# A change to a kernel

A Trainium2 kernel in Tile. Each change is traced through the code before it is run; then its result is given, and at the end why.

## The inputs

From the reference program:

~~~python
D_MODEL = 1024
BATCH = 1
SEQ = 256
DEPTH = 2
GRID_W = 64
CTX_LEN = 256
HEAD_DIM = 64
MIX_HEADS = D_MODEL // HEAD_DIM
A_Q_HEADS = MIX_HEADS // 2
A_KV_HEADS = A_Q_HEADS // 4
B_Q_HEADS = MIX_HEADS - A_Q_HEADS
B_KV_HEADS = B_Q_HEADS // 4
WINDOW = 128
BLOCK = 128
NA_ROWS = 8
NA_COLS = 16
NA_QCOLS = 16
NA_KCOLS = NA_QCOLS + NA_COLS
C_HEADS = D_MODEL // (2 * HEAD_DIM)
C_V_DIM = 2 * HEAD_DIM
D_FF = 4 * D_MODEL
ROPE_THETA = 10000.0
EPS = 1e-6
A_QW = A_Q_HEADS * HEAD_DIM
A_KVW = A_KV_HEADS * HEAD_DIM
B_QW = B_Q_HEADS * HEAD_DIM
B_KVW = B_KV_HEADS * HEAD_DIM
EVEN_WIDTHS = (A_QW, A_KVW, A_KVW, B_QW, B_KVW, B_KVW)
EVEN_IN = A_QW + 2 * A_KVW + B_QW + 2 * B_KVW
EVEN_OUT = A_QW + B_QW
C_QKW = C_HEADS * 2 * HEAD_DIM
C_VW = C_HEADS * C_V_DIM
ODD_IN = 2 * C_QKW + C_VW
MLA_HEADS = D_MODEL // 2 // HEAD_DIM
MLA_NOPE = 64
MLA_ROPE = 32
MLA_QK = MLA_NOPE + MLA_ROPE
MLA_V = HEAD_DIM
Q_LORA = 3 * D_MODEL // 8
KV_LORA = D_MODEL // 4
Q_BLOCK = 128
def setup_inputs(seed=0):
    out = dict(first_inputs(seed))
    for name, value in second_inputs(seed + 1).items():
        if name != "x":
            out[name + "_2"] = value
    return out
def setup_inputs(seed=0):
    import zlib
    import numpy as np
    out = dict(_drawn_inputs(seed))
    spreads = {}
    factors = {'norm1_g': 3.989,
     'a_sink': 8.0,
     'b_rpb': 8.0,
     'lam_q1': 8.0,
     'subln_g': 3.911,
     'attn_norm_2': 4.921,
     'g_cq_2': 8.0,
     'g_ckv_2': 8.0,
     'g_mla_q_2': 8.0,
     'g_mla_k_2': 8.0,
     'g_dil_q_2': 8.0,
     'g_dil_k_2': 8.0,
     'ffn_norm_2': 2.846,
     'conv_b_2': 5.841}
    for name, (base, spread) in spreads.items():
        noise = np.random.default_rng([zlib.crc32(name.encode()), seed]).standard_normal(out[name].shape)
        drawn = base * np.exp(spread * noise) if base else spread * noise
        out[name] = jnp.asarray(drawn.astype(out[name].dtype))
    for name, factor in factors.items():
        out[name] = (out[name] * factor).astype(out[name].dtype)
    return out
~~~

## The kernel

This version passes the check below. Parts that the changes do not touch are left out, as marked.

~~~python
import math
import numpy as np
import concourse.bass as bass
import concourse.tile as tile
from concourse import mybir
F32 = mybir.dt.float32
F32R = mybir.dt.float32r
BF16 = mybir.dt.bfloat16
I32 = mybir.dt.int32
AF = mybir.ActivationFunctionType
OP = mybir.AluOpType
AX = mybir.AxisListType
PSUM = bass.MemoryType.PSUM
DRAM = bass.MemoryType.DRAM
P = 128
D = 1024
NT = 256
KD = D // P
# ... lines 19 to 21 left out
EPS = 1e-6
# ... lines 23 to 25 left out
MLA_SCALE = 96 ** -0.5
# ... lines 27 to 31 left out
def shape_constants():
    p = np.arange(P)[:, None]
    parts = {}
# ... lines 35 to 50 left out
    where, at = {}, 0
# ... lines 52 to 58 left out
             + ((rel % 16 == 0) & (np.abs(rel) <= 1024)))
    logc = np.where(count > 0, -np.log(np.maximum(count, 1)), BIG)
# ... lines 61 to 66 stand in the diff
        self.n = 0
        self.flip = 0
    def name(self, s):
        self.n += 1
        return f"{s}_{self.n}"
    def unit(self, tag, shape=(P, 512), dtype=F32):
        t = self.pu.tile([P, 512], dtype, tag=tag, name=self.name(tag), bufs=self.bufs[tag])
        if len(shape) == 3:
            return t[:, :shape[1] * shape[2]].rearrange("p (a b) -> p a b", a=shape[1])
        return t[:, :shape[1]]
    def ps(self, tag):
        return self.pp.tile([P, 512], F32, tag=tag, name=self.name(tag), bufs=self.banks[tag])
    def small(self, w, dtype=F32):
        return self.psm.tile([P, 8], dtype, tag="sm", name=self.name("sm"))[:, :w]
    def load(self, src, shape):
        _, k, c = shape
        t = self.pw.tile([P, 2048], F32, tag="raw", name=self.name("raw"))
# ... lines 84 to 86 left out
    def weights(self, src, k, c):
        nc = self.nc
        raw, rt = self.load(src, (P, k, c))
        res = []
# ... lines 91 to 99 left out
    def weights_cols(self, src):
        raw, _ = self.load(src, (P, KD, 256))
        res = []
        for f in range(2):
            hi, lo = (v.rearrange("p (k c) -> p k c", k=KD) for v in self.hilo())
            self.split(raw[:, :, f * P:(f + 1) * P], hi, lo)
            res.append((hi, lo))
        return res
    def hilo(self):
        return (self.ph.tile([P, 1024], F32R, tag="hi", name=self.name("hi")),
                self.pl.tile([P, 1024], F32R, tag="lo", name=self.name("lo")))
    def mm3(self, out, lhs, rhs, first, last):
        (lh, ll), (rh, rl) = lhs, rhs
        mm = self.nc.tensor.matmul
        mm(out, lh, rh, start=first, stop=False)
        mm(out, lh, rl, start=False, stop=False)
        mm(out, ll, rh, start=False, stop=last)
    def setup(self):
# ... lines 118 to 124 left out
        self.ident = self.c["ident"]
        va = self.unit("e")
        self.va_rows = {}
        at = 0
# ... lines 129 to 145 left out
        self.cx = [self.pc.tile([P, D], F32, name=f"cx{t}") for t in range(2)]
# ... lines 147 to 149 left out
        ps = self.ps("t")
        nc.tensor.transpose(ps[:, :at], va[:at, :P], self.ident[:at, :at])
        self.va = self.pc.tile([P, P], F32, name="va")
        nc.vector.tensor_copy(self.va[:, :at], ps[:, :at])
        self.mhalf = self.pc.tile([P, 8], F32, name="mhalf")
# ... lines 155 to 157 left out
        cc = self.va[:, 0:16]
        e = self.unit("e")[:, :16]
        nc.scalar.activation(e, cc, AF.Exp, scale=-1.0)
# ... lines 161 to 171 left out
        self.ada = {}
        self.gate = {}
    def col(self, name, k):
        a = self.va_rows[name] + k
        return self.va[:, a:a + 1]
    def rsqrt(self, out, ss, n):
        w = out.shape[1]
        t = self.small(w)
        self.nc.vector.tensor_scalar(t, ss, 1.0 / n, EPS, op0=OP.mult, op1=OP.add)
        self.nc.gpsimd.tensor_tensor(out, t, self.mhalf[:, :w], op=OP.pow)
    def ada_chunk(self, layer, j, bank="y"):
        nc, i = self.nc, self.i
# ... lines 184 to 190 stand in the diff
        for k in range(8):
            g = k % 4
# ... lines 193 to 197 left out
        kind, half = divmod(j, 2)
        if kind in (2, 5):
            for s in range(2):
# ... lines 201 to 206 left out
                self.gate[layer, kind, s, half] = g
            return
        pt = self.ps(bank)
        for q in range(4):
            nc.tensor.transpose(pt[:, q * P:(q + 1) * P], ev[:, q * P:(q + 1) * P], self.ident)
        if half == 0:
            self.ada[layer, kind] = self.pc.tile([P, 8, 2], F32, name=self.name("ada"))
# ... lines 214 to 269 stand in the diff
        if gate is None:
            nc.vector.tensor_tensor(dst[:, cols], ps, dst[:, cols], op=OP.add)
            return
# ... lines 273 to 279 stand in the diff
            for s, dst in streams:
                for t in range(2):
                    ts = slice(t * P, t * P + P)
                    ps = self.ps("y")
                    for k in range(KD):
# ... lines 285 to 312 stand in the diff
                return (ps, (aT[f][0][:, ts], aT[f][1][:, ts]), (wd[f][0][:, c], wd[f][1][:, c]))
            if g < ng - 1:
                for f in range(4):
                    for t in range(2):
                        for h in range(2):
                            self.mm3(*down(y[t][h], f, t, h), g == 0 and f == 0, False)
            else:
                for t in range(2):
                    for h in range(2):
# ... lines 322 to 327 stand in the diff
                        ps = self.ps("t")
                        for f in range(4):
                            self.mm3(*down(ps, f, 2 + t, h), f == 0, f == 3)
# ... lines 331 to 337 stand in the diff
        cos = self.c["rcos"].rearrange("p (t c) -> p t c", t=2)[:, t, None, :].to_broadcast([P, nh, 64])
        sin = self.c["rsin"].rearrange("p (t g r c) -> p t g r c", t=2, g=2, r=2)[:, t]
        s4 = ps.rearrange("p (h g r c) -> p h g r c", g=2, r=2, c=16)
        u = self.unit("e")[:, :nh * 64]
        u4 = u.rearrange("p (h g r c) -> p h g r c", g=2, r=2, c=16)
        nc.vector.tensor_tensor(dst.rearrange("p (h c) -> p h c", c=64), ps.rearrange("p (h c) -> p h c", c=64), cos,
                                op=OP.mult)
        for g in range(2):
            for r in range(2):
                nc.vector.tensor_tensor(u4[:, :, g, r, :], s4[:, :, g, 1 - r, :],
                                        sin[:, g, r, None, :].to_broadcast([P, nh, 16]), op=OP.mult)
        nc.gpsimd.tensor_tensor(dst, dst, u, op=OP.add)
    def split_T(self, srcs, scale=None, rows=P, tag="qk"):
        nc = self.nc
        ps = self.ps("t")
        n = len(srcs) * P
        if n > 256:
            hi, lo = self.unit(tag, dtype=F32R), self.unit(tag, dtype=F32R)
        else:
            u = self.unit(tag, (P, 2, 256), F32R)
            hi, lo = u[:, 0], u[:, 1]
        for t, s in enumerate(srcs):
            nc.tensor.transpose(ps[:rows, t * P:(t + 1) * P], s, self.ident)
        self.split(ps[:rows, :n], hi[:rows, :n], lo[:rows, :n], scale)
        return hi[:rows, :n], lo[:rows, :n]
    def split(self, src, hi, lo, scale=None):
        nc = self.nc
        if scale is None:
            nc.scalar.activation(hi, src, AF.Copy)
            nc.vector.tensor_tensor(lo, src, hi.bitcast(F32), op=OP.subtract)
        else:
            nc.scalar.activation(hi, src, AF.Copy, scale=scale)
            nc.vector.scalar_tensor_tensor(lo, src, scale, hi.bitcast(F32), op0=OP.mult, op1=OP.subtract)
# ... lines 371 to 373 left out
        mm(ps, qh[qs], kh[ks], start=True, stop=False)
        mm(ps, qh[qs], kl[ks], start=False, stop=False)
        mm(ps, ql[qs], kh[ks], start=False, stop=True)
    def biased(self, dst, ps, bias, off, m, nk, init=BIG):
# ... lines 378 to 382 left out
        self.nc.vector.tensor_tensor_reduce(dst, ps, b, 1.0, init, op0=OP.add, op1=OP.min, accum_out=m)
    def exp(self, dst, src, m, d):
        self.nc.scalar.activation(dst, src, AF.Exp, bias=m, scale=-1.0, accum_out=d)
    def with_sink(self, m, d, sink):
        t = self.small(m.shape[1])
        self.nc.scalar.activation(t, m, AF.Exp, bias=sink)
# ... lines 389 to 391 left out
        ps = self.ps("t")
        for k, b in enumerate(blocks):
            nc.tensor.transpose(ps[:, k * P:(k + 1) * P], b, self.ident)
        pt = self.unit("pt")
# ... lines 396 to 398 left out
    def square_unit(self, q, k, rows, ks, bias=None, sink=None, scale=None):
        nc = self.nc
        ps = self.ps("s")
        p3 = ps.rearrange("p (t k) -> p t k", t=2)
# ... lines 403 to 420 left out
    def long_unit(self, q, k, rows, qt, bias, sink=None):
        nc = self.nc
        ps = self.ps("s")
# ... lines 424 to 434 left out
        for kt in range(nk):
# ... lines 436 to 439 left out
    def even_bias(self, h):
        nc = self.nc
        full = self.pbias.tile([P, 640], F32, tag="bias", name=self.name("bias"))
        nc.gpsimd.memset(full[:, 384:], 0.0)
        raw = full[:, :384].rearrange("p (m c) -> p m c", m=6)
# ... lines 445 to 449 left out
        mask = self.c["nmask"][:, None, :].to_broadcast([P, 6, 64])
        nc.vector.scalar_tensor_tensor(raw, raw, -1.0, mask, op0=OP.mult, op1=OP.add)
# ... lines 452 to 462 stand in the diff
        sink = self.pc.tile([P, 2, 8], F32, name="sink")
        s = i["a_sink"]
        nc.scalar.dma_start(sink[:, 0, :], bass.AP(tensor=s.tensor, offset=s.offset, ap=[[0, P], [1, 8]]))
# ... lines 466 to 472 stand in the diff
                elif t < 2 and c == 1:
                    self.rope1(u[:, :P], ps[:, :P], t, 2)
                    nc.scalar.activation(u[:, P:], ps[:, P:], AF.Copy)
                else:
                    nc.scalar.activation(u, ps, AF.Copy)
# ... lines 478 to 481 left out
        kT, qT, bias = {}, {}, {}
        def prep(n):
            part, hp = divmod(n, 4)
            q0, k0 = (0, 512) if part == 0 else (768, 1280)
            if hp % 2 == 0:
                g = hp // 2
                ks = []
                for t in range(4):
                    u = self.yp.tile([P, 128], F32, tag="kd", name=self.name("kd"), bufs=4).rearrange("p (a b) -> p a b", a=2)
                    nc.gpsimd.tensor_copy(u, cols(t, k0 + g * 64, k0 + g * 64 + 64)[:, None, :].to_broadcast([P, 2, 64]))
                    ks.append(u.rearrange("p a b -> p (a b)"))
                kT[part, g] = self.split_T(ks, tag="kT")
            qT[n] = self.split_T([cols(t, q0 + hp * P, q0 + hp * P + P) for t in range(4)], -MIX_SCALE)
            if part == 1:
                bias[n] = [self.even_bias(hp * 2 + half) for half in range(2)]
        oT = [[], []]
        def heads(n):
# ... lines 499 to 512 left out
            hi, lo = self.unit("xT", (P, 2, 256), F32R), self.unit("xT", (P, 2, 256), F32R)
# ... lines 514 to 519 left out
        fill = {1: ((0, 6),), 2: ((0, 7), (0, 8)), 3: ((0, 9), (0, 4)), 4: ((0, 5), (1, 2)), 5: ((1, 3), (1, 0)), 6: ((1, 1),)}
        for n in range(8):
            if n == 3:
                chunk(2)
            if n < 7:
                prep(n + 1)
# ... lines 526 to 544 stand in the diff
        e = self.small(2)
        nc.vector.tensor_reduce(e, pr, axis=AX.X, op=OP.add)
        nc.scalar.activation(e, e, AF.Exp)
        self.nlam = self.pc.tile([P, 1], F32, name="nlam")
        nc.vector.tensor_tensor(self.nlam, e[:, 1:2], e[:, 0:1], op=OP.subtract)
        nc.vector.tensor_scalar(self.nlam, self.nlam, -LAM_INIT, None, op0=OP.add)
# ... lines 551 to 571 stand in the diff
            u = qk[g]
            qT[h] = self.split_T([u[t][:, 0, c] for t in range(2)], -MIX_SCALE)
            kT[h] = self.split_T([u[0][:, 1, c], u[1][:, 1, c], u[2][:, 0, c], u[2][:, 1, c]], tag="kT")
        po = {}
        def head(h):
            g, c = h // 2, slice(h % 2 * P, h % 2 * P + P)
            if h % 2 == 0:
                po[g] = self.ps("o")
            p3 = po[g].rearrange("p (t c) -> p t c", t=2)
# ... lines 581 to 600 left out
        def finish(g):
            sq, ss, r = self.unit("e"), self.small(4), self.small(4)
            p3 = po[g].rearrange("p (n c) -> p n c", n=4)
# ... lines 604 to 614 left out
            hi, lo = self.unit("xT", (P, 2, 256), F32R), self.unit("xT", (P, 2, 256), F32R)
# ... lines 616 to 619 left out
        for h in range(8):
            if h % 2 == 0 and h < 6:
                group(h // 2 + 1)
            if h < 7:
                prep(h + 1)
            head(h)
            if 1 < h < 5:
                self.ada_chunk(1, 2 * h)
# ... lines 628 to 670 stand in the diff
        magic = 1.5 * 2.0 ** 23
        nc.vector.tensor_scalar(n, ang, float(np.float32(1 / (2 * math.pi))), magic, op0=OP.mult, op1=OP.add)
        nc.vector.tensor_scalar(n, n, -magic, None, op0=OP.add)
# ... lines 674 to 685 left out
        nc.vector.tensor_scalar(ab, ab, -1.0, math.pi / 2, op0=OP.mult, op1=OP.add)
# ... lines 687 to 689 left out
        self.msin = self.pc.tile([P, 2, 2, 16], F32, name="msin")
        a3, b3 = ang.rearrange("p (t c) -> p t c", t=2), ab.rearrange("p (t c) -> p t c", t=2)
# ... lines 692 to 705 stand in the diff
        s = scr[:]
        rows = self.pdram.tile([P, 4096], F32, name="rows")
# ... lines 708 to 712 left out
        raw = self.pbias.tile([P, 640], F32, tag="bias", name=self.name("bias"))[:, :384]
        s = self.rows[:]
        nc.scalar.dma_start(raw, bass.AP(tensor=s.tensor, offset=s.offset + h * 512 + P, ap=[[4095, P], [1, 384]]))
        return raw
    def head_norm(self, dst, src, nh, w, eng=None):
        nc = self.nc
        sq, ss, r = self.unit("e"), self.small(nh), self.small(nh)
        s3 = sq[:, :nh * w].rearrange("p (h c) -> p h c", h=nh)
        nc.scalar.activation(s3, src, AF.Square)
        nc.vector.tensor_reduce(ss, s3, axis=AX.X, op=OP.add)
        self.rsqrt(r, ss, w)
        nc.vector.tensor_tensor(dst, src, r[:, :, None].to_broadcast([P, nh, w]), op=OP.mult)
# ... lines 725 to 731 left out
        nc.vector.tensor_tensor(dst, src, cos, op=OP.mult)
        nc.vector.tensor_tensor(dst, dst, u.rearrange("p h r c -> p h (r c)"), op=OP.add)
    def dense_heads(self, items, vs, bias=(None, None)):
        po = self.ps("o")
        pts = [self.square_unit(q, k, rows, slice(0, 256), b) for (q, k, rows), b in zip(items, bias)]
        self.values(po[:, :256], pts, vs, 256)
        hl = self.unit("xT", (P, 2, 256), F32R)
        self.split(po[:, :256], hl[:, 0], hl[:, 1])
# ... lines 740 to 763 stand in the diff
                ss, r = self.lss[t], self.small(2)
                u = self.unit("e")
                nc.scalar.activation(u[:, :384], cq[:, :384], AF.Square, accum_out=ss[:, 0:1])
                nc.scalar.activation(u[:, :256], ckv[:, :256], AF.Square, accum_out=ss[:, 1:2])
                nc.scalar.activation(u[:, :32], ckv[:, 256:288], AF.Square, accum_out=ss[:, 2:3])
                self.rsqrt(r[:, 0:1], ss[:, 0:1], 384)
# ... lines 770 to 777 left out
        def latents_T():
            for k in range(5):
                g = self.col("g_cq_2", l * 3 + k) if k < 3 else self.col("g_ckv_2", l * 2 + k - 3)
                a = k * P if k < 3 else (k - 3) * P
                cT.append(self.split_T([u[k // 3][:, a:a + P] for u in lat], g, tag="gate"))
        def latent_heads(grp):
# ... lines 784 to 786 left out
            qn, kn, kv = [], [], []
            for t in range(2):
                ts = slice(t * P, t * P + P)
                pq = self.ps("y")
                for k in range(3):
                    self.mm3(pq[:, :384], (cT[k][0][:, ts], cT[k][1][:, ts]), wq[k], k == 0, k == 2)
# ... lines 793 to 827 stand in the diff
                h0 = n % 2 * 2
                qT[n] = [self.split_T([u[:, h0 + half, :] for u in qn], rows=96) for half in range(2)]
                kT[n] = [self.split_T([u[:, h0 + half, :] for u in kn], rows=96, tag="kT") for half in range(2)]
        def heads(n):
# ... lines 832 to 864 stand in the diff
        for g in range(ng):
            c0 = g * 256
            us = [self.weights_cols(wu[:, o + c0:o + c0 + 256]) for o in (0, FF2)]
            aT = []
            for f in range(2):
                ps = self.ps("st"[f])
                p3 = ps.rearrange("p (a b) -> p a b", a=2)
                t = self.unit("e", (P, 2, 256))
                for a in range(2):
                    wh, wl = us[a][f]
                    for k in range(KD):
                        self.mm3(p3[:, a], (wh[:, k], wl[:, k]), (his[k], los[k]), k == 0, k == KD - 1)
                    cc = l * 44 + a * NFF2 + g * 2 + f
                    vb = self.vb
# ... lines 879 to 889 left out
            ws = self.weights(wd[c0:c0 + 256, :], 2, D)
# ... lines 891 to 893 left out
            if g < ng - 1:
                for f in range(2):
                    for t in range(2):
                        for h in range(2):
                            self.mm3(*down(f, t, h), g == 0 and f == 0, False)
            else:
                for t in range(2):
                    for h in range(2):
# ... lines 902 to 907 stand in the diff
        self.bufs = {"xT": 16, "A": 12, "qk": 4, "kT": 4, "e": 4, "pt": 2, "gate": 6}
        with (tc.tile_pool(name="pc", bufs=1) as self.pc, tc.tile_pool(name="pr", bufs=1) as self.pr,
              tc.tile_pool(name="pw", bufs=3) as self.pw, tc.tile_pool(name="ph", bufs=6) as self.ph,
              tc.tile_pool(name="pl", bufs=6) as self.pl, tc.tile_pool(name="psm", bufs=32) as self.psm,
              tc.tile_pool(name="yp", bufs=2) as self.yp, tc.tile_pool(name="pp", bufs=8, space=PSUM) as self.pp,
              tc.tile_pool(name="pdram", bufs=1, space=DRAM) as self.pdram,
              tc.tile_pool(name="pbias", bufs=3) as self.pbias, tc.tile_pool(name="pu", bufs=1) as self.pu):
            self.whole = stages > 1
            self.setup()
            self.even_layer()
            if stages > 1:
# ... lines 919 to 926 stand in the diff
        'g_mla_k_2', 'g_dil_q_2', 'g_dil_k_2', 'w_out_2', 'ffn_norm_2', 'w_up_2', 'conv_w_2', 'conv_b_2', 'w_down_2']
def build(nc, inputs, stages=5):
    arrays, aps = {}, {}
    given = {n: np.ascontiguousarray(inputs[n]) for n in _INS}
    given["const_a"], given["const_b"] = CONST_A, CONST_B
# ... lines 932 to 945 left out
~~~

## The check

Each version is built for the chip and then run in the instruction-level simulator with its race detector on. The run must end, and the outputs must be finite and agree with the reference within bounds. A version can fail by a data race, a semaphore race, a deadlock, NaN or inf, wrong values, a read of memory that it has not written, or a refusal by the build. The simulator fills memory that was never written with NaN and refuses most reads of bytes that still belong to an earlier tile. Tile gives a tile its slot at its first write; tiles of one tag take their slots in the order in which the code first writes them, while other ready work may be reordered; a deadlock over slots is found when the kernel is built.

## Change 1, to the kernel above

~~~diff
--- before.py
+++ after.py
@@ -61,6 +61,55 @@
     b = np.concatenate([hot, np.broadcast_to(logc[None, :], (32, 512))], axis=1)
     return np.ascontiguousarray(a, np.float32), where, np.ascontiguousarray(b, np.float32)
 CONST_A, WHERE_A, CONST_B = shape_constants()
+ALL = ((0, 0), (0, 1), (1, 0), (1, 1))
+LATENT = ALL[:2]
+class Features:
+    def __init__(self, net, scale, bias=None, joint=False, tag=lambda n: "xT"):
+        self.net, self.scale, self.bias, self.joint, self.tag = net, scale, bias, joint, tag
+        self.slots, self.r = {}, {}
+    def parts(self, s):
+        s = 0 if self.joint else s
+        if s not in self.slots:
+            nt = 512 if self.joint else 256
+            per = 512 // nt
+            his, los = [], []
+            for n in range(KD // per):
+                hi, lo = (self.net.unit(self.tag(2 * n + q), dtype=F32R) for q in range(2))
+                his += [hi[:, q * nt:(q + 1) * nt] for q in range(per)]
+                los += [lo[:, q * nt:(q + 1) * nt] for q in range(per)]
+            self.slots[s] = his, los
+        return self.slots[s]
+    def columns(self, s, t):
+        a = (s * 256 if self.joint else 0) + t * P
+        return slice(a, a + P)
+    def tile(self, s, t, k):
+        his, los = self.parts(s)
+        c = self.columns(s, t)
+        return his[k][:, c], los[k][:, c]
+    def fill(self, s, t, src, r=None, halves=(0, 1)):
+        net, nc = self.net, self.net.nc
+        if r is not None:
+            self.r[s, t] = r
+        if (s, t) not in self.r:
+            self.r[s, t] = net.rms(src)
+        r = self.r[s, t]
+        for h in halves:
+            u = net.unit("qk")
+            nc.vector.tensor_scalar(u, src[h], r, D ** 0.5, op0=OP.mult, op1=OP.mult)
+            ps = net.ps("t")
+            for q in range(4):
+                nc.tensor.transpose(ps[:, q * P:(q + 1) * P], u[:, q * P:(q + 1) * P], net.ident)
+            for q in range(4):
+                k, v = h * 4 + q, ps[:, q * P:(q + 1) * P]
+                hi, lo = self.tile(s, t, k)
+                if self.bias is None:
+                    net.split(v, hi, lo, self.scale(k, s))
+                else:
+                    y = net.yp.tile([P, 256], F32, tag="y", name=net.name("y"))[:, :P]
+                    nc.scalar.activation(y, v, AF.Identity, scale=self.scale(k, s), bias=self.bias(k, s))
+                    net.split(y, hi, lo)
+def halves(x):
+    return x[:, :512], x[:, 512:]
 class Net:
     def __init__(self, tc, ins, out):
         self.tc, self.nc, self.i, self.out = tc, tc.nc, ins, out
@@ -184,7 +233,7 @@
         ps = self.ps(bank)
         t = self.ph.tile([P, 1024], F32, tag="hi", name=self.name("ev"))
         ev, b = t[:, :512], t[:1, 512:]
-        nc.sync.dma_start(b, i["ada_b"][layer:layer + 1, j * 512:(j + 1) * 512])
+        nc.scalar.dma_start(b, i["ada_b"][layer:layer + 1, j * 512:(j + 1) * 512])
         raws = [self.load(i["ada_w"][layer, h * 512:(h + 1) * 512, j * 512:(j + 1) * 512], (P, 4, 512))[0]
                 for h in range(2)]
         bg = j % 4
@@ -214,56 +263,32 @@
         t = self.ada[layer, kind]
         nc.vector.tensor_reduce(t[:, half * 4:half * 4 + 4, :],
                                 pt.rearrange("p (q g m) -> p q m g", q=4, g=4)[:, :, 0:2, :], axis=AX.X, op=OP.add)
-        if kind in (1, 4) and half == 1:
-            a = self.va_rows["norm1_g" if kind == 1 else "norm2_g"] + layer * 8
-            g = self.va[:, a:a + 8]
+        if kind in (1, 4):
+            a = self.va_rows["norm1_g" if kind == 1 else "norm2_g"] + layer * 8 + half * 4
+            g, t = self.va[:, a:a + 4], t[:, half * 4:half * 4 + 4, :]
             nc.vector.tensor_scalar(t, t, 1.0, None, op0=OP.add)
-            nc.vector.tensor_tensor(t, t, g[:, :, None].to_broadcast([P, 8, 2]), op=OP.mult)
-    def rms(self, src, scratch):
-        ss, r = self.small(1), self.small(1)
-        self.nc.scalar.activation(scratch.bitcast(BF16), src, AF.Square, accum_out=ss)
-        self.rsqrt(r, ss, D)
+            nc.vector.tensor_tensor(t, t, g[:, :, None].to_broadcast([P, 4, 2]), op=OP.mult)
+    def ada_column(self, layer, kind):
+        return lambda k, s: self.ada[layer, kind][:, k, s:s + 1]
+    def sum_squares(self, halves):
+        ss, u = self.small(2), self.unit("pt")
+        for h, v in enumerate(halves):
+            self.nc.scalar.activation(u[:, h * 256:h * 256 + 256].bitcast(BF16), v, AF.Square, accum_out=ss[:, h:h + 1])
+        return ss
+    def rms(self, halves):
+        ss, r = self.sum_squares(halves), self.small(1)
+        self.nc.vector.tensor_scalar(r, ss[:, 0:1], D * EPS, ss[:, 1:2], op0=OP.add, op1=OP.add)
+        self.nc.gpsimd.tensor_tensor(r, r, self.mhalf[:, :1], op=OP.pow)
         return r
-    def to_features(self, srcs, scale, bias=None):
-        nc = self.nc
-        nt = len(srcs) * P
-        per = 512 // nt
-        tiles = [self.unit("qk") for _ in srcs]
-        rs = [self.rms(t, u) for t, u in zip(srcs, tiles)]
-        his, los = [], []
-        for k in range(KD):
-            if k % 4 == 0:
-                if k:
-                    tiles = [self.unit("qk") for _ in srcs]
-                for t, r, u in zip(srcs, rs, tiles):
-                    nc.vector.tensor_scalar(u, t[:, k * P:k * P + 512], r, None, op0=OP.mult)
-            if k % per == 0:
-                ps, hi, lo = self.ps("t"), self.unit("xT", dtype=F32R), self.unit("xT", dtype=F32R)
-            o = (k % per) * nt
-            for t, u in enumerate(tiles):
-                nc.tensor.transpose(ps[:, o + t * P:o + (t + 1) * P], u[:, (k % 4) * P:(k % 4 + 1) * P], self.ident)
-            for s in range(len(srcs) // 2):
-                sl = slice(o + s * 256, o + s * 256 + 256)
-                if bias is None:
-                    self.split(ps[:, sl], hi[:, sl], lo[:, sl], scale(k, s))
-                else:
-                    y = self.yp.tile([P, 256], F32, tag="y", name=self.name("y"))
-                    nc.vector.tensor_scalar(y, ps[:, sl], scale(k, s), bias(k, s), op0=OP.mult, op1=OP.add)
-                    self.split(y, hi[:, sl], lo[:, sl])
-            his.append(hi[:, o:o + nt])
-            los.append(lo[:, o:o + nt])
-        return his, los
     def project(self, xT, toks, w, c0, c1):
-        his, los = xT
         n = c1 - c0
         step = 2048 // n // 2 * 2
         ws = [v for k in range(0, KD, step)
               for v in self.weights(w[k * P:min(k + step, KD) * P, c0:c1], min(step, KD - k), n)]
-        for t in toks:
-            s = slice(t * P, (t + 1) * P)
+        for s, t in toks:
             ps = self.ps("y")
             for k in range(KD):
-                self.mm3(ps[:, :n], (his[k][:, s], los[k][:, s]), ws[k], k == 0, k == KD - 1)
+                self.mm3(ps[:, :n], xT.tile(s, t, k), ws[k], k == 0, k == KD - 1)
             yield ps
     def add_gated(self, dst, cols, ps, gate):
         nc = self.nc
@@ -273,7 +298,7 @@
         t = self.unit("e")
         nc.vector.tensor_tensor(t, ps, gate, op=OP.mult)
         nc.vector.tensor_tensor(dst[:, cols], dst[:, cols], t, op=OP.add)
-    def out_proj(self, oT, streams, w, gates):
+    def out_proj(self, oT, streams, w, gates, done):
         for h in range(2):
             c = slice(h * 512, h * 512 + 512)
             ws = [v for q in range(2) for v in self.weights(w[q * 512:(q + 1) * 512, c], 4, 512)]
@@ -285,28 +310,32 @@
                         oh, ol = oT[s][k]
                         self.mm3(ps, (oh[:, ts], ol[:, ts]), ws[k], k == 0, k == KD - 1)
                     self.add_gated(dst[t], c, ps, gates(s, h))
-    def mlp(self, layer, xT, nt, gates, filler=lambda g: None):
-        nc = self.nc
-        his, los = xT
+                    if h == 1:
+                        done(s, t)
+    def mlp(self, layer, xT, nt, gates, done, tag="A", filler=lambda g: None):
+        nc = self.nc
+        his, los = xT.parts(0)
         w1, w2 = self.i["mlp_w1"][layer], self.i["mlp_w2"][layer]
         y = [[self.ps("yo"[h]) for h in range(2)] for _ in range(2)]
         ng = FF // 512
         for g in range(ng):
             c0 = g * 512
             aT = []
-            for f in range(4):
-                if f % 2 == 0:
-                    wu = self.weights_cols(w1[:, c0 + f * P:c0 + f * P + 256])
-                ps = self.ps("s" if nt == 512 else "st"[f % 2])
-                wh, wl = wu[f % 2]
-                for k in range(KD):
-                    self.mm3(ps[:, :nt], (wh[:, k], wl[:, k]), (his[k], los[k]), k == 0, k == KD - 1)
-                r, ah, al = self.unit("e"), self.unit("A", dtype=F32R), self.unit("A", dtype=F32R)
-                nc.scalar.activation(r[:, :nt], ps[:, :nt], AF.Relu)
-                nc.scalar.activation(ah[:, :nt], r[:, :nt], AF.Square)
-                nc.vector.scalar_tensor_tensor(r[:, :nt], ps[:, :nt], 0.0, r[:, :nt], op0=OP.max, op1=OP.mult)
-                nc.vector.tensor_tensor(al[:, :nt], r[:, :nt], ah[:, :nt].bitcast(F32), op=OP.subtract)
-                aT.append((ah, al))
+            for f in range(0, 4, 2):
+                wu = self.weights_cols(w1[:, c0 + f * P:c0 + f * P + 256])
+                pss = [self.ps("s" if nt == 512 else "st"[j]) for j in range(2)]
+                parts = (slice(0, 256), slice(256, 512)) if g == 0 and f == 0 and nt == 512 else (slice(0, nt),)
+                for c in parts:
+                    for (wh, wl), ps in zip(wu, pss):
+                        for k in range(KD):
+                            self.mm3(ps[:, c], (wh[:, k], wl[:, k]), (his[k][:, c], los[k][:, c]), k == 0, k == KD - 1)
+                for ps in pss:
+                    r, ah, al = self.unit("e"), self.unit(tag, dtype=F32R), self.unit(tag, dtype=F32R)
+                    nc.scalar.activation(r[:, :nt], ps[:, :nt], AF.Relu)
+                    nc.scalar.activation(ah[:, :nt], r[:, :nt], AF.Square)
+                    nc.vector.scalar_tensor_tensor(r[:, :nt], ps[:, :nt], 0.0, r[:, :nt], op0=OP.max, op1=OP.mult)
+                    nc.vector.tensor_tensor(al[:, :nt], r[:, :nt], ah[:, :nt].bitcast(F32), op=OP.subtract)
+                    aT.append((ah, al))
             wd = [w for q in range(2) for w in self.weights(w2[c0 + q * 256:c0 + (q + 1) * 256, :], 2, D)]
             def down(ps, f, t, h):
                 ts, c = slice(t * P, t * P + P), slice(h * 512, h * 512 + 512)
@@ -322,6 +351,7 @@
                         for f in range(4):
                             self.mm3(*down(y[t][h], f, t, h), False, f == 3)
                         self.add_gated(self.x[t], slice(h * 512, h * 512 + 512), y[t][h], gates(0, h))
+                    done(0, t)
             if nt == 512:
                 for t in range(2):
                     for h in range(2):
@@ -331,7 +361,9 @@
                         u = self.unit("e")
                         c = slice(h * 512, h * 512 + 512)
                         nc.vector.tensor_tensor(u, ps, gates(1, h), op=OP.mult)
-                        nc.gpsimd.tensor_tensor(self.cx[t][:, c], self.cx[t][:, c], u, op=OP.add)
+                        (nc.vector if g == ng - 1 else nc.gpsimd).tensor_tensor(self.cx[t][:, c], self.cx[t][:, c], u, op=OP.add)
+                    if g == ng - 1:
+                        done(1, t)
             filler(g)
     def rope1(self, dst, ps, t, nh):
         nc = self.nc
@@ -452,11 +484,15 @@
         return full
     def even_layer(self):
         nc, i = self.nc, self.i
-        for j in (2, 3, 0, 1):
-            self.ada_chunk(0, j)
         w = i["even_w_in"][0]
-        sc, sh = self.ada[0, 1], self.ada[0, 0]
-        xT = self.to_features(self.x + self.cx, lambda k, s: sc[:, k, s:s + 1], lambda k, s: sh[:, k, s:s + 1])
+        sc, sh = self.ada_column(0, 1), self.ada_column(0, 0)
+        xT = Features(self, sc, sh, joint=True)
+        for h in range(2):
+            self.ada_chunk(0, 2 + h)
+            self.ada_chunk(0, h)
+            for s, src in enumerate((self.x, self.cx)):
+                for t in range(2):
+                    xT.fill(s, t, halves(src[t]), halves=(h,))
         self.rpb = self.pdram.tile([64, 3720], F32, name="rpb")
         r = i["b_rpb"]
         nc.scalar.dma_start(self.rpb, bass.AP(tensor=r.tensor, offset=r.offset, ap=[[0, 64], [1, 3720]]))
@@ -466,7 +502,7 @@
         nc.vector.tensor_scalar(sink[:, 1, :], sink[:, 0, :], -1.0, None, op0=OP.mult)
         qkv = [[None] * 3 for _ in range(4)]
         def chunk(c):
-            for t, ps in enumerate(self.project(xT, range(4), w, c * 512, c * 512 + 512)):
+            for t, ps in enumerate(self.project(xT, ALL, w, c * 512, c * 512 + 512)):
                 u = self.unit("A")
                 if t < 2 and c == 0:
                     self.rope1(u, ps, t, 8)
@@ -526,19 +562,26 @@
             heads(n)
             for l, j in fill.get(n, ()):
                 self.ada_chunk(l, j)
-        self.out_proj(oT, ((0, self.x), (1, self.cx)), i["even_w_out"][0], lambda s, h: self.gate[0, 2, s, h])
+        xT = Features(self, self.ada_column(0, 4), self.ada_column(0, 3), joint=True, tag=lambda n: "A" if n < 12 else "kT")
+        res = (self.x, self.cx)
+        self.out_proj(oT, ((0, self.x), (1, self.cx)), i["even_w_out"][0], lambda s, h: self.gate[0, 2, s, h],
+                      lambda s, t: xT.fill(s, t, halves(res[s][t])))
         for j in (10, 11):
             self.ada_chunk(0, j)
-        sc2, sh2 = self.ada[0, 4], self.ada[0, 3]
-        xT = self.to_features(self.x + self.cx, lambda k, s: sc2[:, k, s:s + 1], lambda k, s: sh2[:, k, s:s + 1])
+        self.odd_xT = Features(self, self.ada_column(1, 1), self.ada_column(1, 0))
+        setup = self.second_setup()
         self.mlp(0, xT, 512, lambda s, h: self.gate[0, 5, s, h],
-                 lambda g: (self.second_setup(), self.lam()) if g == 1 and self.whole else None)
-    def lam(self):
+                 (lambda s, t: self.odd_xT.fill(s, t, halves(res[s][t]))) if self.whole else lambda s, t: None, "xT",
+                 lambda g: next(setup, None) if self.whole else None)
+    def lam_load(self):
         nc, i = self.nc, self.i
-        t = self.unit("kT")
+        t = self.unit("qk")
         for n, name in enumerate(("lam_q1", "lam_k1", "lam_q2", "lam_k2")):
             s = i[name]
             nc.scalar.dma_start(t[:, n * 64:n * 64 + 64], bass.AP(tensor=s.tensor, offset=s.offset, ap=[[0, P], [1, 64]]))
+        return t
+    def lam(self, t):
+        nc = self.nc
         v = t[:, :256].rearrange("p (m two c) -> p m two c", m=2, two=2)
         pr = t[:, 256:384].rearrange("p (m c) -> p m c", m=2)
         nc.vector.tensor_tensor(pr, v[:, :, 0, :], v[:, :, 1, :], op=OP.mult)
@@ -551,21 +594,20 @@
     def odd_layer(self):
         nc, i = self.nc, self.i
         w = i["odd_w_in"][0]
-        sc, sh = self.ada[1, 1], self.ada[1, 0]
-        xT = self.to_features(self.x + self.cx, lambda k, s: sc[:, k, s:s + 1], lambda k, s: sh[:, k, s:s + 1])
+        xT = self.odd_xT
         qk, vs, qT, kT, oT = {}, {}, {}, {}, []
         def group(g):
             c = g * 256
             qk[g] = [self.unit("A", (P, 2, 256)) for _ in range(3)]
             vs[g] = [self.unit("A", (P, 2, 256)) for _ in range(2)]
-            for t, ps in enumerate(self.project(xT, range(4), w, 1024 + c, 1024 + c + 256)):
+            for t, ps in enumerate(self.project(xT, LATENT, w, c, c + 256)):
+                self.rope1(qk[g][t][:, 0], ps[:, :256], t, 4)
+            for t, ps in enumerate(self.project(xT, ALL, w, 1024 + c, 1024 + c + 256)):
                 if t < 2:
                     self.rope1(qk[g][t][:, 1], ps[:, :256], t, 4)
                 else:
                     nc.scalar.activation(qk[g][2][:, t - 2], ps[:, :256], AF.Copy)
-            for t, ps in enumerate(self.project(xT, range(2), w, c, c + 256)):
-                self.rope1(qk[g][t][:, 0], ps[:, :256], t, 4)
-            for t, ps in enumerate(self.project(xT, range(4), w, 2048 + c, 2048 + c + 256)):
+            for t, ps in enumerate(self.project(xT, ALL, w, 2048 + c, 2048 + c + 256)):
                 nc.scalar.activation(vs[g][t // 2][:, t % 2], ps[:, :256], AF.Copy)
         def prep(h):
             g, c = h // 2, slice(h % 2 * P, h % 2 * P + P)
@@ -628,43 +670,64 @@
                 self.ada_chunk(1, 2 * h + 1)
         for j in (10, 11):
             self.ada_chunk(1, j)
-        self.out_proj([oT], ((0, self.x),), i["odd_w_out"][0], lambda s, h: self.gate[1, 2, s, h])
-        sc2, sh2 = self.ada[1, 4], self.ada[1, 3]
-        xT = self.to_features(self.x, lambda k, s: sc2[:, k, s:s + 1], lambda k, s: sh2[:, k, s:s + 1])
-        self.mlp(1, xT, 256, lambda s, h: self.gate[1, 5, s, h])
-        fg = [self.unit("A") for _ in range(3)]
+        xT = Features(self, self.ada_column(1, 4), self.ada_column(1, 3))
+        self.out_proj([oT], ((0, self.x),), i["odd_w_out"][0], lambda s, h: self.gate[1, 2, s, h],
+                      lambda s, t: xT.fill(0, t, halves(self.x[t])))
+        fg = [self.unit("kT") for _ in range(2)]
         f = i["final_g"]
         for h in range(2):
             nc.scalar.dma_start(fg[h], bass.AP(tensor=f.tensor, offset=f.offset + h * 512, ap=[[0, P], [1, 512]]))
-        for t in range(2):
-            r = self.rms(self.x[t], fg[2])
+        self.second_xT = self.second_features("attn_norm_2", 0)
+        def done(s, t):
+            src = halves(self.x[t])
+            ss = self.sum_squares(src)
+            v = [self.unit("gate") for _ in range(2)]
             for h in range(2):
-                c = slice(h * 512, h * 512 + 512)
-                nc.vector.scalar_tensor_tensor(self.x[t][:, c], self.x[t][:, c], r, fg[h], op0=OP.mult, op1=OP.mult)
+                nc.vector.tensor_tensor(v[h], src[h], fg[h], op=OP.mult)
+            sv = self.sum_squares(v)
+            r = self.small(2)
+            nc.vector.tensor_scalar(r[:, 0:1], ss[:, 0:1], D * EPS, ss[:, 1:2], op0=OP.add, op1=OP.add)
+            nc.vector.tensor_scalar(r[:, 1:2], r[:, 0:1], EPS, sv[:, 0:1], op0=OP.mult, op1=OP.add)
+            nc.vector.tensor_tensor(r[:, 1:2], r[:, 1:2], sv[:, 1:2], op=OP.add)
+            nc.gpsimd.tensor_tensor(r, r, self.mhalf[:, :2], op=OP.pow)
+            self.second_xT.fill(0, t, v, r=r[:, 1:2])
+            for h in range(2):
+                nc.gpsimd.tensor_scalar(src[h], v[h], r[:, 0:1], D ** 0.5, op0=OP.mult, op1=OP.mult)
+        self.mlp(1, xT, 256, lambda s, h: self.gate[1, 5, s, h], done)
+    def second_features(self, norm, l):
+        return Features(self, lambda k, s: self.col(norm, l * 8 + k))
     def second_setup(self):
         nc, i = self.nc, self.i
         self.vb = self.pc.tile([P, 4, 88], F32, name="vb")
-        ps = self.ps("t")
-        for n in range(4):
-            u = self.unit("kT")
+        us = [self.unit("qk") for _ in range(4)]
+        for n, u in enumerate(us):
             if n < 3:
                 for l in range(2):
                     nc.scalar.dma_start(u[l * 44:(l + 1) * 44, :P], i["conv_w_2"][l, n].rearrange("(k p) -> k p", p=P))
             else:
                 nc.scalar.dma_start(u[:88, :P], i["conv_b_2"].rearrange("l (k p) -> (l k) p", p=P))
-            nc.tensor.transpose(ps[:, n * P:n * P + 88], u[:88, :P], self.ident[:88, :88])
-        nc.vector.tensor_copy(self.vb, ps.rearrange("p (n c) -> p n c", n=4)[:, :, :88])
         self.gm = self.pc.tile([P, 2, 2, 96], F32, name="gm")
         for n, name in enumerate(("g_mla_q_2", "g_mla_k_2")):
             g = i[name]
             nc.scalar.dma_start(self.gm[:, n], bass.AP(tensor=g.tensor, offset=g.offset, ap=[[0, P], [96, 2], [1, 96]]))
-        nc.vector.tensor_scalar(self.gm[:, 0], self.gm[:, 0], -MLA_SCALE, None, op0=OP.mult)
         pos_i = self.pc.tile([P, 2], I32, name="pos_i")
         pos = i["positions_2"]
         nc.scalar.dma_start(pos_i, bass.AP(tensor=pos.tensor, offset=pos.offset, ap=[[1, P], [P, 2]]))
+        yield
+        ps = self.ps("t")
+        for n, u in enumerate(us):
+            nc.tensor.transpose(ps[:, n * P:n * P + 88], u[:88, :P], self.ident[:88, :88])
+        nc.vector.tensor_copy(self.vb, ps.rearrange("p (n c) -> p n c", n=4)[:, :, :88])
+        lam = self.lam_load()
+        nc.vector.tensor_scalar(self.gm[:, 0], self.gm[:, 0], -MLA_SCALE, None, op0=OP.mult)
+        cb = [self.unit("qk")[:32] for _ in range(2)]
+        for n in range(2):
+            nc.scalar.dma_start(cb[n], i["const_b"][:, n * 512:n * 512 + 512])
+        rb = self.small(8)
+        nc.scalar.dma_start(rb[:32], i["rel_bias_2"])
         pf = self.small(2)
         nc.vector.tensor_copy(pf, pos_i)
-        u = self.unit("kT")
+        u = self.unit("qk")
         ang, n, ab = u[:, 0:32], u[:, 32:64], u[:, 64:96]
         for t in range(2):
             nc.vector.tensor_scalar(ang[:, t * 16:t * 16 + 16], self.c["inv"], pf[:, t:t + 1], None, op0=OP.mult)
@@ -692,14 +755,11 @@
         for r in range(2):
             nc.scalar.activation(self.mcos[:, :, r, :], b3, AF.Sin)
             nc.scalar.activation(self.msin[:, :, r, :], a3, AF.Sin, scale=(-1.0, 1.0)[r])
-        cb = [self.unit("kT")[:32] for _ in range(2)]
-        for n in range(2):
-            nc.scalar.dma_start(cb[n], i["const_b"][:, n * 512:n * 512 + 512])
-        rb = self.small(8)
-        nc.scalar.dma_start(rb[:32], i["rel_bias_2"])
+        yield
+        self.lam(lam)
         ps = self.ps("t")
         nc.tensor.matmul(ps[:8, :], rb[:32], cb[0], start=True, stop=True)
-        t8 = self.unit("kT")
+        t8 = self.unit("qk")
         nc.vector.scalar_tensor_tensor(t8[:8], ps[:8, :], -1.0, cb[1][:8], op0=OP.mult, op1=OP.add)
         scr = self.pdram.tile([8, 512], F32, name="scr")
         nc.scalar.dma_start(scr, t8[:8])
@@ -740,24 +800,27 @@
         return hl[:, 0], hl[:, 1]
     def second_layer(self, l):
         nc, i = self.nc, self.i
-        xT = self.to_features(self.x, lambda k, s: self.col("attn_norm_2", l * 8 + k))
+        xT = self.second_xT
         w = i["w_in_2"][l]
         qT, kT, oT, mla = {}, {}, {}, {}
-        dil = [[self.unit("A", (P, 2, 256)) for _ in range(2)] for _ in range(3)]
+        dil = {}
         def dilated(g):
+            qk = [self.unit("A", (P, 2, 256)) for _ in range(2)]
+            v = self.unit("A", (P, 2, 256))
+            dil[g] = qk, v
             for c in range(3):
                 c0 = 672 + c * 512 + g * 256
-                for t, ps in enumerate(self.project(xT, range(2), w, c0, c0 + 256)):
+                for t, ps in enumerate(self.project(xT, LATENT, w, c0, c0 + 256)):
                     if c < 2:
-                        self.head_norm(dil[c][t][:, g].rearrange("p (h c) -> p h c", h=4),
+                        self.head_norm(qk[t][:, c].rearrange("p (h c) -> p h c", h=4),
                                        ps[:, :256].rearrange("p (h c) -> p h c", h=4), 4, 64)
                     else:
-                        nc.scalar.activation(dil[c][t][:, g], ps[:, :256], AF.Copy)
+                        nc.scalar.activation(v[:, t], ps[:, :256], AF.Copy)
         lat = []
         def latents():
             raw = [[self.unit("xT") for _ in range(2)] for _ in range(2)]
             for h, (a, b) in enumerate(((0, 384), (384, 672))):
-                for t, ps in enumerate(self.project(xT, range(2), w, a, b)):
+                for t, ps in enumerate(self.project(xT, LATENT, w, a, b)):
                     nc.scalar.activation(raw[t][h][:, :b - a], ps[:, :b - a], AF.Copy)
             for t in range(2):
                 cq, ckv = raw[t]
@@ -793,35 +856,37 @@
                 pk = self.ps("y")
                 for k in range(2):
                     self.mm3(pk, (cT[3 + k][0][:, ts], cT[3 + k][1][:, ts]), wk[k], k == 0, k == 1)
-                q = self.unit("A")[:, :384].rearrange("p (h c) -> p h c", h=4)
+                u, v = self.unit("A"), self.unit("A")
+                q, kk = (z[:, :384].rearrange("p (h c) -> p h c", h=4) for z in (u, v))
                 self.head_norm(q, pq[:, :384].rearrange("p (h c) -> p h c", h=4), 4, 96)
                 nc.gpsimd.tensor_tensor(q, q, gq[:, None, :].to_broadcast([P, 4, 96]), op=OP.mult)
                 self.rope2(q[:, :, 64:], q[:, :, 64:], t, 4)
                 qn.append(q)
-                v = self.unit("A")
-                nc.scalar.activation(v, pk, AF.Copy)
-                v3 = v.rearrange("p (h c) -> p h c", h=4)
+                p3 = pk.rearrange("p (h c) -> p h c", h=4)
                 sq, ss, r = self.unit("e"), self.small(4), self.small(4)
                 s3 = sq[:, :256].rearrange("p (h c) -> p h c", h=4)
-                nc.scalar.activation(s3, v3[:, :, :64], AF.Square)
+                nc.scalar.activation(s3, p3[:, :, :64], AF.Square)
                 nc.vector.tensor_reduce(ss, s3, axis=AX.X, op=OP.add)
                 nc.vector.tensor_scalar(ss, ss, self.lss[t][:, 2:3], None, op0=OP.add)
                 self.rsqrt(r, ss, 96)
-                kk = self.unit("A")[:, :384].rearrange("p (h c) -> p h c", h=4)
-                nc.vector.tensor_tensor(kk[:, :, :64], v3[:, :, :64], r[:, :, None].to_broadcast([P, 4, 64]), op=OP.mult)
+                vs = []
+                for z, h in ((u, 0), (v, 2)):
+                    nc.scalar.activation(z[:, 384:].rearrange("p (h c) -> p h c", h=2), p3[:, h:h + 2, 64:], AF.Copy)
+                    vs += [z[:, 384:448], z[:, 448:]]
+                kv.append(vs)
+                nc.vector.tensor_tensor(kk[:, :, :64], p3[:, :, :64], r[:, :, None].to_broadcast([P, 4, 64]), op=OP.mult)
                 nc.gpsimd.tensor_tensor(kk[:, :, :64], kk[:, :, :64], gk[:, None, :64].to_broadcast([P, 4, 64]), op=OP.mult)
                 nc.vector.tensor_tensor(kk[:, :, 64:], self.lkr[t][:, 0, None, :].to_broadcast([P, 4, 32]),
                                         r[:, :, None].to_broadcast([P, 4, 32]), op=OP.mult)
                 kn.append(kk)
-                kv.append(v3)
             mla[grp] = (qn, kn, kv)
         bias = {}
         def prep(n):
             if n < 4:
                 c = slice(n % 2 * P, n % 2 * P + P)
                 g = n // 2
-                qT[n] = self.split_T([u[:, g, c] for u in dil[0]], self.col("g_dil_q_2", l))
-                kT[n] = self.split_T([u[:, g, c] for u in dil[1]], self.col("g_dil_k_2", l), tag="kT")
+                qT[n] = self.split_T([u[:, 0, c] for u in dil[g][0]], self.col("g_dil_q_2", l))
+                kT[n] = self.split_T([u[:, 1, c] for u in dil[g][0]], self.col("g_dil_k_2", l), tag="kT")
                 bias[n] = [self.dilated_bias(n * 2 + half) for half in range(2)]
             else:
                 qn, kn, _ = mla[n // 2 - 2]
@@ -832,33 +897,37 @@
             if n < 4:
                 c = [slice((n % 2 * 2 + half) * 64, (n % 2 * 2 + half) * 64 + 64) for half in range(2)]
                 oT[4 + n] = self.dense_heads([(qT[n], kT[n], slice(half * 64, half * 64 + 64)) for half in range(2)],
-                                             [[dil[2][kt][:, n // 2, cc] for cc in c] for kt in range(2)], bias[n])
+                                             [[dil[n // 2][1][:, kt, cc] for cc in c] for kt in range(2)], bias[n])
             else:
                 kv, h0 = mla[n // 2 - 2][2], n % 2 * 2
                 oT[n - 4] = self.dense_heads([(qT[n][half], kT[n][half], slice(0, 96)) for half in range(2)],
-                                             [[kv[kt][:, h0 + half, 64:] for half in range(2)] for kt in range(2)])
+                                             [[kv[kt][h0 + half] for half in range(2)] for kt in range(2)])
+        latents()
         dilated(0)
+        latents_T()
+        latent_heads(0)
+        order = (0, 1, 4, 5, 2, 3, 6, 7)
         prep(0)
-        for n in range(8):
-            if n == 0:
+        for m, n in enumerate(order):
+            if m == 0:
                 dilated(1)
-            elif n == 1:
-                latents()
-            elif n == 2:
-                latents_T()
-            elif n == 3:
-                latent_heads(0)
-            elif n == 4:
+            elif m == 2:
                 latent_heads(1)
-            if n < 7:
-                prep(n + 1)
+            if m < 7:
+                prep(order[m + 1])
             heads(n)
-        self.out_proj([oT], ((0, self.x),), i["w_out_2"][l], lambda s, h: None)
-        xT = self.to_features(self.x, lambda k, s: self.col("ffn_norm_2", l * 8 + k))
-        self.ffn(l, xT)
-    def ffn(self, l, xT):
+        xT = self.second_features("ffn_norm_2", l)
+        self.out_proj([oT], ((0, self.x),), i["w_out_2"][l], lambda s, h: None, lambda s, t: xT.fill(0, t, halves(self.x[t])))
+        self.second_xT = self.second_features("attn_norm_2", 1)
+        def done(s, t):
+            if l == 0:
+                self.second_xT.fill(0, t, halves(self.x[t]))
+            else:
+                nc.sync.dma_start(self.out[0, t * P:(t + 1) * P, :], self.x[t])
+        self.ffn(l, xT, done)
+    def ffn(self, l, xT, done):
         nc, i = self.nc, self.i
-        his, los = xT
+        his, los = xT.parts(0)
         wu, wd = i["w_up_2"][l], i["w_down_2"][l]
         y = [[self.ps("yo"[h]) for h in range(2)] for _ in range(2)]
         ng = NFF2 // 2
@@ -902,6 +971,7 @@
                         for f in range(2):
                             self.mm3(*down(f, t, h), False, f == 1)
                         self.add_gated(self.x[t], slice(h * 512, h * 512 + 512), y[t][h], None)
+                    done(0, t)
     def emit(self, stages=5):
         tc = self.tc
         self.banks = {"y": 2, "o": 2, "s": 2, "t": 2}
@@ -919,8 +989,9 @@
                 self.odd_layer()
             for l in range(min(2, stages - 2)):
                 self.second_layer(l)
-            for t in range(2):
-                self.nc.sync.dma_start(self.out[0, t * P:(t + 1) * P, :], self.x[t])
+            if stages < 4:
+                for t in range(2):
+                    self.nc.sync.dma_start(self.out[0, t * P:(t + 1) * P, :], self.x[t])
 _INS = ['x', 'c', 'ctx', 'c_ctx', 'ada_w', 'ada_b', 'norm1_g', 'norm2_g', 'even_w_in', 'even_w_out', 'a_sink', 'b_rpb',
         'odd_w_in', 'odd_w_out', 'lam_q1', 'lam_k1', 'lam_q2', 'lam_k2', 'subln_g', 'mlp_w1', 'mlp_w2', 'final_g',
         'positions_2', 'rel_bias_2', 'attn_norm_2', 'w_in_2', 'g_cq_2', 'g_ckv_2', 'w_uq_2', 'w_ukv_2', 'g_mla_q_2',
~~~

### Trace

1. Hunks in order.
- `Features` class: lazy hi/lo tiles (16 units joint, 8 per stream otherwise); `fill` uses tags "qk", PSUM "t", "y", and ScalarE Identity with scale and bias.
- `ada_chunk`: the `b` load moves to the scalar queue; the (1+scale)·gain step runs per half.
- `sum_squares`/`rms` use a "pt" scratch; `to_features` is removed; `project` takes (s, t).
- `out_proj`, `mlp`, `ffn` gain `done`; `mlp` gains `tag`, two live `pss`, and column parts at g=0, f=0.
- `even_layer`: interleaved ada and fill; the second xT sits on "A"×12 plus "kT"×4; `mlp` activations go on "xT"; `second_setup` becomes a generator on "qk".
- `lam_load` split off; `odd_layer` uses `odd_xT`, q projection first, `fg` on "kT", final norm on "gate".
- `second_layer`: new "A" layout, new head order; output DMA moves into `done`.

2. Arithmetic. (ss+D·EPS)^-0.5·√D equals (ss/D+EPS)^-0.5, taking `mhalf` as -0.5 from its use in `rsqrt`. For the final norm x' = v·√D/√S with S = ss+D·EPS, so normalising x' gives v·√D/√(Σv²+EPS·S). `r[:, 1:2]` is `r0*EPS + sv0 + sv1`, which is that sum. `u[:, h*256:h*256+256].bitcast(BF16)` holds 512 elements, matching a 512-wide half. In the first fill, h=0 reads `ada[0,1][:, 0:4]` and `ada[0,0][:, 0:4]`, written by chunks 2 and 0 just before. `ada[0,4]` and `ada[0,3]` come from chunks 6 to 9, filled at n=1..3; `ada[1,1]`, `ada[1,0]` by n=6. Every column is written before its read.

3. PSUM flags in `mlp`, g=0, f=0: each `ps` gets columns 0:256 with `start` at k=0 through k=7, then 256:512 with a new `start`. The Trainium skill, "PSUM — Partial Sum Buffer", states that first_mm clears the bank's bits and not its data. The first group is complete when the second starts, so its sums survive. Two `pss` fit "s" with 2 banks.

4. Can the second even xT get slots? `out_proj` fills at h=1 after (0,0). The 12 "A" units were qkv, all read by the end of `heads(7)`; the 4 "kT" units likewise. `oT` lives on "xT". No holder waits on the fill. At h=1 the "y" banks and weights cycle independently, so `out_proj` runs to its end and frees `oT`.

5. `mlp(0)` with activations on "xT" (16 slots): 8 units per g, each freed after that g's down matmuls. At g=7: 8 aT live, `done(0,0)` writes `odd_xT` stream 0, 8 units (k=0..7, per=2), total 16. The nt==512 loop for t=0 runs both h, then `done(1,0)` writes stream 1 and needs 8 more "xT" slots. Who frees them? The aT of g=7 are last read by `self.mm3(*down(ps, f, 2 + t, h), ...)` at t=1, later in program order. Do those matmuls depend on the fill? They need `ps = self.ps("t")`, and tiles of one tag are first written in code order.

6. The "t" sequence at g=7 from the cx loop: D00, D01 (down t=0), F0, F1 (fill (1,0), h=0,1), D10, D11, then two for fill (1,1). With `"t": 2`, F0 and F1 take the banks of D00 and D01 once `nc.vector.tensor_tensor(u, ps, gates(1, h), ...)` has read them. F0 is first written by its transposes, which need only `u` on "qk". F0 is released when `nc.scalar.activation(y, v, AF.Identity, ...)` has read all four q. `odd_xT` has a bias, so each q writes a `y` of tag "y" in `yp` with `bufs=2`, and `y` is released by `net.split(y, hi, lo)`, which first writes hi/lo on "xT".

7. Running it: q=0 takes y slot 0, and its split needs "xT" slots for his[0], los[0]; all 16 are held (8 aT, 8 stream 0, the latter read in `odd_layer`). q=1 takes y slot 1 and targets the same unit (k=0,1 share it), also blocked. q=2 needs a y slot; none frees. F0 stays held. F1's activations need y slots too, so F1 stays held. D10 needs a "t" bank and must follow F1 in tag order; both banks are held. aT are released only after D10 and D11. The cycle: D10 → "t" bank of F0 → "y" slot → split → "xT" slot → aT release → D10.

8. Is the count of 16 exact? aT: f in (0, 2), two `ps` each, `ah` and `al` each: 8 units with tag "xT", since the call passes `"xT"` as the sixth argument after `done`. Checking positions: `mlp(0, xT, 512, gates, done, "xT", filler)` matches `(layer, xT, nt, gates, done, tag, filler)`. `odd_xT` is not joint: `nt=256`, `per=2`, `range(4)` × 2 units = 8 per stream, default tag "xT". `self.bufs["xT"]` is 16 and the diff leaves it. Every aT[f] is read by `down(ps, f, 3, h)` for f=0..3, so none frees early; release is per tile although t=0..2 columns are done. Stream 0 units are read by `group(0)` projections, which need "A" slots (freed after the g=7 up matmuls) and "y" banks (freed by `add_gated`), so they may be reordered earlier; but stream 0 is read again by `group(3)`, issued at h=4 of the head loop, after heads that need stream 1 keys. It does not free. The first even xT and `oT` are dead by then and are already counted as free. `self.whole` is true for stages=5. The demand is 24 against 16, with the cycle of step 7 closing on printed lines.

9. Could `done(1,0)` be placed after t=1? The diff puts `if g == ng - 1: done(1, t)` at the indent of `for h`, inside `for t`, so it runs between D01 and D10. The line writing `ps = self.ps("t")` is printed inside the h loop. The order of step 6 holds.

10. Remaining places, briefly. The filler holds four "qk" units `us` from g=0 to g=1; at g=1 `lam`, `cb[0]`, `cb[1]`, `u` take four after the transposes; at g=2 `t8` needs one, freed by `u` or `lam`. Lines 674 to 690 are left out. `mlp(1)`: xT 8 on "xT", `second_xT` 8 more, aT on "A": 16 fits once `oT` is dead. `done` takes two "gate" units beside gates (1,5); 6 slots. `second_layer` "A": dil 3+3, latent heads 4+4, with dil[0] dead before m=2 ends; lines 770 to 786 are left out. These come after the g=7 point of the first `mlp`.

11. Weighing: arithmetic and PSUM flags close. The slot cycle at g=7 of the first `mlp` rests on tag-order first writes, two "t" banks, two "y" slots and 16 "xT" slots, and holds on every schedule. A slot deadlock is found at build, before any run-time fault. The forecast is a deadlock.

Verdict before the run: it deadlocks (chance of passing: 7 in 100).

### Result

The version deadlocked.

~~~text
DeadlockException: Deadlock detected!
Tile bias_2169_10762 (needed by I-10763, InstDMACopy from kernel.py::775) is waiting for a slot of tag 'bias' of pool 'pbias' (bufs=3); all of that tag's slots are held by bias_2122_10523, bias_2123_10525, bias_2168_10760.
Tile y_1221_5781 (needed by I-5782, InstMatmult from kernel.py::163) is waiting for a slot of tag 'y' of pool 'pp' (bufs=2); all of that tag's slots are held by y_1212_5707, y_1214_5739.
Tile hi_1228_5899 (needed by I-5901, InstActivation from kernel.py::398) is waiting for a slot of tag 'hi' of pool 'ph' (bufs=6); all of that tag's slots are held by hi_1105_5322, hi_1107_5326, hi_1110_5332, hi_1112_5336, hi_1217_5773, hi_1219_5777.
Tile t_1183_5607 (needed by I-5608, InstMatmult from kernel.py::163) is waiting for a slot of tag 't' of pool 'pp' (bufs=2); all of that tag's slots are held by t_1164_5555, t_1178_5586.
Tile xT_1165_5560 (needed by I-5570, InstActivation from kernel.py::398) is waiting for a slot of tag 'xT' of pool 'pu' (bufs=16); all of that tag's slots are held by xT_1086_5233, xT_1087_5234, xT_1089_5240, xT_1090_5241, xT_1099_5307, xT_1100_5308, xT_1102_5314, xT_1103_5315, xT_1121_5384, xT_1122_5385, xT_1123_5386, xT_1124_5387, xT_1125_5388, xT_1126_5389, xT_1127_5390, xT_1128_5391.
Tile y_1175_5576 (needed by I-5577, InstActivation from kernel.py::109) is waiting for a slot of tag 'y' of pool 'yp' (bufs=2); all of that tag's slots are held by y_1173_5568, y_1174_5572.
Tile raw_1266_6231 (needed by I-6232, InstDMACopy from kernel.py::134) is waiting for a slot of tag 'raw' of pool 'pw' (bufs=3); all of that tag's slots are held by raw_1227_5897, raw_1246_6031, raw_1255_6105.
If the tiles on a line above must be live at the same time, raise bufs= for their tag or give some of them another tag.
  line 1014, in kernel: arrays = build(nc, inputs)
  line 1007, in build: with tile.TileContext(nc) as tc:
~~~

## Trying a fix

Step 7 found it: y_1175 waits in pool yp, xT_1165 on 16 held tiles, and t_1183, the t=1 cx down product, behind t_1164 and t_1178. Running done(1, t) after both cx iterations releases the eight activation tiles first.

~~~diff
--- before.py
+++ after.py
@@ -363,5 +363,6 @@
                         nc.vector.tensor_tensor(u, ps, gates(1, h), op=OP.mult)
                         (nc.vector if g == ng - 1 else nc.gpsimd).tensor_tensor(self.cx[t][:, c], self.cx[t][:, c], u, op=OP.add)
-                    if g == ng - 1:
+                if g == ng - 1:
+                    for t in range(2):
                         done(1, t)
             filler(g)
~~~

All four cx products now precede the stream 1 fills, so eight xT tiles become free while stream 0 keeps eight: 16 in all. The t, e and y waits then clear. The odd projection also peaks at 16 xT tiles, and its gate and A counts and those of the second mlp appear to fit. Left-out lines of finish, latents and ffn, and values or races hidden behind the deadlock, are the remaining risk. Chance of passing: 76 in 100.

The patched version passed the check.

The run confirms that placing the stream 1 fills after both cx trips breaks the cycle, for the simulator check only, as the patched version was not run on a chip. The patch cures the fault for the check and gives up only the start of the t=0 stream 1 fill before the t=1 products. The counts for `finish`, the latents and `ffn` rested partly on left-out lines; the pass bears them out without showing those lines. No other place shows the same slip.

## Why change 1 failed

The deciding rule is Tile's slot rule: a tile takes its slot at its first write, and tiles of one tag are first written in code order. The bounds `"xT": 16`, `"t": 2` and `yp` `bufs=2` come from the code. Before the change the first `mlp` kept its activations on "A", and `to_features` filled the odd layer's features only after that `mlp`, so no fill stood between its down products.

On a chip. The build stops while the instructions are being ordered, so no program exists and nothing reaches a chip.

The trace in hindsight. Steps 6 and 7 decided it, with the 8 + 8 count of step 8, and they hold. Step 10 errs in two details: the filler's trips g=0 to g=2 come before the g=7 point, not after it, and of the lines it calls left out, 686, 690 and 778 to 783 are printed. Step 2 took `mhalf` as -0.5 without its printed value, and step 10 rested on left-out lines for `second_setup` and the latents. The patched version keeps that code unchanged, which settles those doubts for the simulator check only. The trace named no second fault, and the run showed none.

To carry over. When a callback that allocates tiles is placed inside a loop, count the live tiles of each tag at that point, and check whether the last readers of the current holders need a bank or slot of a tag that the callback takes first in code order.
